# A change to a kernel

A Trainium2 kernel in raw Bass. Each change is traced through the code before it is run; then its result is given, and at the end why.

## The inputs

From the reference program:

~~~python
D_MODEL = 1024
BATCH = 1
SEQ = 2048
DEPTH = 1
CHUNK = 64
N_MIXERS = 3
PLE_DIM = 256
D_FF = 4 * D_MODEL
NORM_EPS = 1e-6
SSM_GROUP = 16
SSM_GROUPS = D_MODEL // SSM_GROUP
SSM_STATE = 64
DT_MIN = 1e-3
DT_MAX = 1e-1
CONV_WIDTH = 3
FOX_HEAD_DIM = 64
FOX_HEADS = D_MODEL // FOX_HEAD_DIM
Q_BLOCK = 128
N_SSM_LAYERS = len(range(0, DEPTH, N_MIXERS))
N_CONV_LAYERS = len(range(1, DEPTH, N_MIXERS))
N_FOX_LAYERS = len(range(2, DEPTH, N_MIXERS))
D_MIX = D_MODEL
EPS = 1e-6
NEG = -1e30
ATT_HEAD_DIM = 64
D_ATT = D_MIX // 4
ATT_HEADS = D_ATT // ATT_HEAD_DIM
ATT_LEFT_CHUNKS = 8
ATT_BAND = (ATT_LEFT_CHUNKS + 1) * CHUNK
MAX_REL = 128
N_REL = 2 * MAX_REL + 1
D_ML = D_MIX // 2
ML_HEADS = 4
ML_HEAD_DIM = D_ML // ML_HEADS
ML_CONV = 4
D_CONV = D_MIX - D_ATT - D_ML
CONV_WIDTH_2 = 31
IN_SIZES = (D_ATT, D_ATT, D_ATT, D_ATT,
            D_ML, D_ML, D_ML, D_ML, D_ML,
            ML_HEADS, ML_HEADS,
            D_CONV, D_CONV, D_CONV)
def setup_inputs(seed=0):
    out = dict(first_inputs(seed))
    for name, value in second_inputs(seed + 1).items():
        if name != "x":
            out[name + "_2"] = value
    return out
def setup_inputs(seed=0):
    import zlib
    import numpy as np
    out = dict(_drawn_inputs(seed))
    spreads = {}
    factors = {'norm_ple': 2.747, 'ssm_lam_re': 8.0, 'ml_b_i_2': 5.173}
    for name, (base, spread) in spreads.items():
        noise = np.random.default_rng([zlib.crc32(name.encode()), seed]).standard_normal(out[name].shape)
        drawn = base * np.exp(spread * noise) if base else spread * noise
        out[name] = __import__('jax').numpy.asarray(drawn.astype(out[name].dtype))
    for name, factor in factors.items():
        out[name] = (out[name] * factor).astype(out[name].dtype)
    return out
~~~

## The kernel

This version passes the check below. Parts that the changes do not touch are left out, as marked.

~~~python
from contextlib import ExitStack
import concourse.bass as bass
from concourse import mybir
ALU = mybir.AluOpType
ACT = mybir.ActivationFunctionType
AX = mybir.AxisListType
F32 = mybir.dt.float32
F32R = mybir.dt.float32r
P = 128
SEQ = 2048
D = 1024
EPS = 1e-6
# ... lines 13 to 31 left out
T = 16
# ... lines 33 to 40 left out
def s5_setup(nc, env, d, ctx):
# ... lines 42 to 50 left out
    rms = sb("s5_rms", [P, T])
# ... lines 52 to 82 left out
    with nc.Block() as block:
# ... lines 84 to 116 left out
        def _(act):
# ... lines 118 to 130 left out
            act.activation(rms[:], ss[:], ACT.Sqrt, scale=1.0 / D, bias=eps[:]).then_inc(rms_sqrt, 1)
# ... lines 132 to 137 left out
        def _(dve):
# ... lines 139 to 209 left out
            then(dve.reciprocal(ss[:], rms[:]))
# ... lines 211 to 537 left out
before = lambda j, by_act: sum(b == by_act for b in BY_ACT[:j])
# ... lines 539 to 1159 left out
def attention(nc, env, d, ctx):
# ... lines 1161 to 1192 left out
    def schedule(engine, stages, extra=None):
        def step(b, par, h, inside):
            for off, stage in stages:
                db, hh = (h + off) // A_HEADS, (h + off) % A_HEADS
                if inside:
                    stage(b + db, (par + db) % 2, hh, KT)
                elif 0 <= b + db < N_QB:
                    stage(b + db, (par + db) % 2, hh, min(b + db + 1, KT))
        for u in range(-2, 6 * A_HEADS):
            step(u // A_HEADS, u // A_HEADS % 2, u % A_HEADS, False)
            if extra:
                extra(u)
        with engine.Fori(3, N_QB // 2 - 1) as b2:
            for par in range(2):
                for h in range(A_HEADS):
                    step(2 * b2 + par, par, h, True)
        for u in range((N_QB - 2) * A_HEADS, N_QB * A_HEADS + 2):
            step(u // A_HEADS, u // A_HEADS % 2, u % A_HEADS, False)
    def need(engine, semaphore, value):
        if not isinstance(value, int) or value > 0:
            engine.wait_ge(semaphore, value)
    with nc.Block() as block:
# ... lines 1215 to 1253 left out
        def _(act):
# ... lines 1255 to 1284 left out
            schedule(act, [(1, weigh), (0, copy)], lambda u: rows.weights(act) if u == ROWS_AT + GateRows.N_SCANS else None)
        @block.vector
        def _(dve):
# ... lines 1288 to 1306 left out
            def scores(b, s, h, nb):
# ... lines 1308 to 1323 left out
            def output(b, s, h, nb):
# ... lines 1325 to 1340 left out
            schedule(dve, [(2, scores), (0, invert), (-1, output), (-2, gate)], extra)
        @block.tensor
        def _(pe):
# ... lines 1344 to 1351 left out
            def scores(b, s, h, nb):
# ... lines 1353 to 1377 left out
            def turn_output(b, s, h, nb):
# ... lines 1379 to 1383 left out
            schedule(pe, [(2, scores), (0, turn), (-1, values), (-2, turn_output)])
# ... lines 1385 to 1390 left out
class GateRows:
# ... lines 1392 to 1419 left out
    def weights(self, act):
# ... lines 1421 to 1469 left out
def mlstm_chunks(nc, env, d, ctx):
# ... lines 1471 to 1479 left out
    sc = sb("m_sc", [P, 2, 4 * H])
# ... lines 1481 to 1504 left out
    names = ("qp sc am dm s kt sd kw num upd c ad den rec h hm sq rn r h2 h3 x om").split()
    S = {n: sem(f"m_{n}_done") for n in names}
    (qp_done, sc_done, am_done, dm_done, s_done, kt_done, sd_done, kw_done, num_done, upd_done, c_done,
     ad_done, den_done, rec_done, h_done, hm_done, sq_done, rn_done, r_done, h2_done, h3_done, x_done, om_done) = S.values()
    ready, va_set, mask_set = sem("m_ready"), sem("m_va_set"), sem("m_mask_set")
    def schedule(engine, stages):
        def step(c, par, inside):
            for off, stage in stages:
                if inside or 0 <= c + off < N_MC:
                    stage(c + off, (par + off) % 2)
        for c in range(-2, 4):
            step(c, c % 2, False)
        with engine.Fori(2, N_MC // 2 - 1) as i:
            for par in range(2):
                step(2 * i + par, par, True)
        for c in range(N_MC - 2, N_MC + 4):
            step(c, c % 2, False)
    with nc.Block() as block:
        @block.sync
        def _(sp):
            for s in range(2):
                sp.sem_inc(st[s], 16)
            sp.dma_start(gain[:], d["ml_gain"]).then_inc(ld_g, 16)
            sp.wait_ge(rows.st, 32)
            def tokens(c):
                return bass.ds(c * MC if isinstance(c, int) else sp.snap(c * MC, min_val=0, max_val=SEQ - MC), MC)
            def load_values(c, s):
                src = d["tm"][tokens(c), 256:256 + M_W].rearrange("p (h n) -> p h n", h=H)
                sp.wait_ge(num_done, c + 1)
                sp.sem_inc(ready, 1)
                sp.wait_ge(upd_done, c + 1)
                sp.sem_inc(ready, 1)
                sp.dma_start(va[:, s, :, 0:P], src).then_inc(va_ld[s], 16)
            def load_keys(c, s):
                src_k, src_q = (d["fm"][M_QK.start + i * H:M_QK.start + (i + 1) * H, :, tokens(c)].rearrange("k p n -> p k n") for i in (1, 0))
                sp.wait_ge(kt_done, c + 1)
                sp.sem_inc(ready, 1)
                sp.dma_start(ks[:, s], src_k).then_inc(kq_ld[s], 16)
                sp.wait_ge(qp_done, c + 1)
                sp.sem_inc(ready, 1)
                sp.dma_start(qr[:, s], src_q).then_inc(kq_ld[s], 16)
            def load_gates(c, s):
                src = d["tm"][tokens(c), 256 + M_W:256 + 3 * M_W]
                sp.wait_ge(h3_done, c + 1)
                sp.sem_inc(ready, 1)
                sp.dma_start(oz[:, s], src).then_inc(oz_ld[s], 16)
            def load_rows(c, s):
                rows = d["rows"][:, :, tokens(c)].partition_broadcast(P)
                sp.wait_ge(am_done, c + 1)
                sp.sem_inc(ready, 1)
                sp.wait_ge(qp_done, c + 1)
                sp.sem_inc(ready, 1)
                sp.dma_start(bc[:, s], rows).then_inc(bc_ld[s], 16)
            def store(c, s):
                dst = d["mixed"][2:2 + H, :, tokens(c)].rearrange("k p n -> p k n")
                sp.wait_ge(om_done, c + 1)
                sp.dma_start(dst, om[:, s]).then_inc(st[s], 16)
            def step(c, par, inside):
                for off, transfer in ((2, load_values), (3, load_keys), (0, load_gates), (4, load_rows), (-3, store)):
                    if inside or 0 <= c + off < N_MC:
                        transfer(c + off, (par + off) % 2)
            for c in range(-4, 4):
                step(c, c % 2, False)
            with sp.Fori(2, N_MC // 2 - 2) as i:
                for par in range(2):
                    step(2 * i + par, par, True)
            for c in range(N_MC - 4, N_MC + 3):
                step(c, c % 2, False)
            for s in range(2):
                sp.wait_ge(st[s], 16 + 16 * (N_MC // 2))
        @block.gpsimd
        def _(pool):
            pool.memset(mask[:], 0.0).then_inc(mask_set, 1)
            pool.wait_ge(mask_set, 1)
            pool.affine_select(out=mask[:], in_=mask[:], compare_op=ALU.is_ge, fill=NEG, base=0,
                               pattern=[[1, MC]], channel_multiplier=-1).then_inc(mask_set, 1)
            pool.sem_inc(qp_done, 2)
            pool.sem_inc(hm_done, 2)
            pool.sem_inc(h3_done, 2)
            pool.wait_ge(tok_done, 3)
            def scalars(c, s):
                pool.wait_ge(kw_done, c + 1)
                pool.wait_ge(den_done, c + 1)
                pool.tensor_copy(sc[:, s, 0:3 * H], tok[:, bass.ds(c, 1)].rearrange("p o n -> p (o n)")).then_inc(sc_done, 1)
                pool.tensor_copy(sc[:, s, 3 * H:], dec[:, :, bass.ds(c, 1)].rearrange("p h o -> p (h o)")).then_inc(sc_done, 1)
            def queries(c, s):
                pool.wait_ge(bc_ld[s], 8 * c + (16 - 8 * s))
                pool.wait_ge(kq_ld[s], 16 * c + (32 - 16 * s))
                pool.wait_ge(num_done, c + 1)
                pool.tensor_tensor(qp[:, s], qr[:, s], bc[:, s, 1], ALU.mult).then_inc(qp_done, 1)
            def gate_o(c, s):
                pool.wait_ge(h_done, c + 2)
                pool.wait_ge(h2_done, c + 1)
                pool.wait_ge(oz_ld[s], 8 * c + (16 - 8 * s))
                pool.tensor_tensor(hm[:, s], hb[:, s], oz[:, s, 0:M_W].rearrange("p (h n) -> p h n", h=H),
                                   ALU.mult).then_inc(hm_done, 1)
            def gate_z(c, s):
                pool.wait_ge(h2_done, c + 3)
                pool.tensor_tensor(hz[:, s], hz[:, s], oz[:, s, M_W:].rearrange("p (h n) -> p h n", h=H),
                                   ALU.mult).then_inc(h3_done, 1)
            schedule(pool, [(1, scalars), (1, queries), (-1, gate_o), (-2, gate_z)])
        @block.scalar
        def _(act):
            act.preload_act_table_set("natural_log_exp_and_others")
            act.sem_inc(dm_done, 2)
            act.sem_inc(kw_done, 2)
            def weights(c, s):
                act.wait_ge(am_done, c + 3)
                act.wait_ge(sc_done, 2 * c + 2)
                act.wait_ge(sd_done, c + 1)
                for h in range(H):
                    step = act.activation(dm[:, s, h], am[:, s, h], ACT.Exp, bias=sc[:, s, h:h + 1])
                step.then_inc(dm_done, 1)
            def weighted_keys(c, s):
                act.wait_ge(kt_done, c + 3)
                act.wait_ge(upd_done, c + 1)
                for h in range(H):
                    step = act.activation(kw[:, s, h], kt_ps[:, h], ACT.Copy, scale=sc[:, s, 2 * H + h:2 * H + h + 1])
                step.then_inc(kw_done, 1)
            def denominators(c, s):
                act.wait_ge(num_done, c + 3)
                act.wait_ge(den_done, c + 1)
                act.activation(two(ad[:, s, :, None]), heads(n_ps)[:, :, :, P:CW], ACT.Abs).then_inc(ad_done, 1)
            def rms(c, s):
                act.wait_ge(hm_done, c + 3)
                for h in range(H):
                    step = act.activation(junk[:, h], hm[:, s, h], ACT.Square, accum_out=ssq[:, s, h:h + 1])
                step.then_inc(sq_done, 1)
                act.wait_ge(sq_done, c + 1)
# ... lines 1634 to 1640 stand in the diff
                dve.sem_inc(S[n], 2)
            dve.memset(va[:, :, :, P:CW], 1.0).then_inc(va_set, 1)
            dve.memset(state[:], 0.0).then_inc(c_done, 1)
            dve.sem_inc(h_done, 1)
            def exponents(c, s):
                dve.wait_ge(bc_ld[s], 8 * c + (16 - 8 * s))
                dve.wait_ge(dm_done, c + 1)
                dve.tensor_tensor(am[:, s], bc[:, s, 0], mask[:, None, :].to_broadcast([P, H, MC]), ALU.add).then_inc(am_done, 1)
            def scores(c, s):
                dve.wait_ge(s_done, c + 1)
                dve.wait_ge(dm_done, c + 3)
                dve.wait_ge(num_done, c + 1)
                dve.scalar_tensor_tensor(sd[:, s], s_ps[s][:], M_SCALE, dm[:, s], ALU.mult, ALU.mult).then_inc(sd_done, 1)
            def quotient(c, s):
                dve.wait_ge(ad_done, c + 1)
                dve.tensor_tensor(dn[:, s], ad[:, s], sc[:, s, H:2 * H], ALU.max).then_inc(den_done, 1)
                dve.wait_ge(den_done, c + 3)
                dve.reciprocal(rc[:, s], dn[:, s]).then_inc(rec_done, 1)
                dve.wait_ge(rec_done, c + 1)
                dve.wait_ge(hm_done, c + 1)
                dve.tensor_tensor(two(hb[:, s]), heads(n_ps)[:, :, :, 0:P],
                                  two(rc[:, s, :, None]).to_broadcast([P, 2, 2, P]), ALU.mult).then_inc(h_done, 1)
            def new_state(c, s):
                dve.wait_ge(upd_done, c + 3)
                dve.wait_ge(sc_done, 2 * c + 2)
                dve.wait_ge(c_done, c + 1)
                for h in range(H):
                    step = dve.scalar_tensor_tensor(state[:, h], state[:, h], sc[:, s, 3 * H + h:3 * H + h + 1], head(u_ps, h),
                                                    ALU.mult, ALU.add)
                step.then_inc(c_done, 1)
            def normalise(c, s):
                dve.wait_ge(r_done, c + 1)
                dve.wait_ge(x_done, c + 1)
                dve.tensor_tensor(hz[:, s], hm[:, s], rr[:, s, :, None].to_broadcast([P, H, P]), ALU.mult).then_inc(h2_done, 1)
            def output(c, s):
                dve.wait_ge(x_done, c + 3)
                dve.wait_ge(st[s], 8 * c + (16 - 8 * s))
                dve.tensor_tensor(om[:, s], x_ps[:], gain[:, :, None].to_broadcast([P, H, MC]), ALU.mult).then_inc(om_done, 1)
            dve.wait_ge(ld_g, 16)
            dve.wait_ge(mask_set, 2)
            dve.wait_ge(turned, 2)
            t = x_ps[:].rearrange("p a b -> p (a b)")[:, 0:3 * H * N_MC].rearrange("p (c n) -> p c n", n=3 * H)
# ... lines 1683 to 1689 stand in the diff
                pe.sem_inc(S[n], 2)
            pe.wait_ge(va_set, 1)
            pe.wait_ge(rows.spread, 1)
            pe.wait_ge(rows.a_done, 7)
            pe.wait_ge(rows.set, 3)
            tok_ps = x_ps[:].rearrange("p a b -> p (a b)")
            for c in range(N_MC):
                for i, r in enumerate((rows.A, rows.C, rows.E)):
                    at = (3 * c + i) * H
                    last = pe.transpose(tok_ps[:, at:at + H], r[:, c * MC:(c + 1) * MC], ident[0:H, 0:H])
            last.then_inc(turned, 1)
            pe.matmul(kt_ps[:].rearrange("p a b -> p (a b)")[:, 0:H * N_MC], rows.one[:], rows.dd[:].rearrange("p h c -> p (h c)"),
                      start=True, stop=True).then_inc(turned, 1)
            pe.wait_ge(tok_done, 3)
            def key_products(c, s):
                pe.wait_ge(kq_ld[s], 16 * c + (32 - 16 * s))
                pe.wait_ge(sd_done, c + 1)
                for h in range(H):
                    last = pe.matmul(s_ps[s][:, h], ks[:, s, h], qr[:, s, h], start=True, stop=True)
                last.then_inc(s_done, 1)
                pe.wait_ge(kw_done, c + 2)
                for h in range(H):
                    last = pe.transpose(kt_ps[:, h], ks[:, s, h], ident[:])
                last.then_inc(kt_done, 1)
            def numerators(c, s):
                pe.wait_ge(va_ld[s], 8 * c + (16 - 8 * s))
                pe.wait_ge(sd_done, c + 3)
                pe.wait_ge(qp_done, c + 3)
                pe.wait_ge(c_done, c + 1)
                pe.wait_ge(h_done, c + 1)
                for h in range(H):
                    pe.matmul(head(n_ps, h), sd[:, s, h], va[:, s, h], start=True, stop=False)
                    last = pe.matmul(head(n_ps, h), qp[:, s, h], state[:, h], start=False, stop=True)
                last.then_inc(num_done, 1)
                pe.wait_ge(kw_done, c + 3)
                for h in range(H):
                    last = pe.matmul(head(u_ps, h), kw[:, s, h], va[:, s, h], start=True, stop=True)
                last.then_inc(upd_done, 1)
            def turn_output(c, s):
                pe.wait_ge(h3_done, c + 3)
                pe.wait_ge(om_done, c) if not isinstance(c, int) or c > 0 else None
# ... lines 1731 to 1737 stand in the diff
OT = P
N_OT = SEQ // OT
def finish(nc, env, d, ctx):
    sb, ps, sem = tools(nc, ctx)
    ident, eps = env["ident"], env["eps"]
    z = sb("cv_z", [P, C_TILES, SEQ])
    acc = sb("cv_acc", [P, C_TILES, SEQ])
    par = sb("cv_par", [P, 2, C_TILES])
    ones = sb("cv_ones", [P, P])
    sq = sb("cv_sq", [P, 2, C_TILES, CN])
    ln, rr = sb("cv_ln", [P, 2, CN]), sb("cv_rr", [P, 2, CN])
    wr = sb("o_wr", [P, 2, D])
    wh, wl = sb("o_wh", [P, KD, D], F32R), sb("o_wl", [P, KD, D], F32R)
    m = sb("o_m", [P, 2, KD, OT])
    mh, ml = sb("o_mh", [P, 2, KD, OT], F32R), sb("o_ml", [P, 2, KD, OT], F32R)
    x = sb("o_x", [P, 2, KD, OT])
    y = sb("o_y", [P, 2, D])
    y_ps = [ps(f"o_y_ps{i}", [P, 2, D // 2]) for i in range(2)]
    x_ps = [ps(f"o_x_ps{i}", [P, 2, D // 2]) for i in range(2)]
    m_ps, v_ps = x_ps
    ld_a, ld_z, ld_p, ones_set, mean, xc_done, sq_done, var, ln_done, r_done, y_norm, s_done, out_done, st_c = (
        sem(f"cv_{n}") for n in ("ld_a ld_z ld_p ones_set mean xc_done sq_done var ln_done r_done y_norm s_done "
                                 "out_done st").split())
    ld_w, ld_m, ld_x, st = ([sem(f"o_{n}{s}") for s in range(2)] for n in ("ld_w", "ld_m", "ld_x", "st"))
    wh_done, wl_done, mh_done, ml_done, y_done, add_done, turned, ready, xs_copied = (
        sem(f"o_{n}") for n in ("wh_done", "wl_done", "mh_done", "ml_done", "y_done", "add_done", "turned", "ready", "xs_copied"))
    with nc.Block() as block:
        @block.sync
        def _(sp):
            for s in range(2):
                sp.sem_inc(st[s], 16)
            sp.dma_start(acc[:], d["cva"].rearrange("k p n -> p k n")).then_inc(ld_a, 16)
            sp.dma_start(par[:], d["cv_par"]).then_inc(ld_p, 16)
            sp.wait_ge(ld_a, 16)
            w = d["w_out"].rearrange("(k p) n -> k p n", p=P)
            for k in range(KD):
                if k >= 2:
                    sp.wait_ge(wl_done, k - 1)
                sp.dma_start(wr[:, k % 2], w[k]).then_inc(ld_w[k % 2], 16)
                if k == 1:
                    sp.dma_start(z[:], d["fm"][C_Z].rearrange("k p n -> p k n")).then_inc(ld_z, 16)
            sp.wait_ge(out_done, C_TILES)
            sp.dma_start(d["mixed"][6:6 + C_TILES].rearrange("k p n -> p k n"), acc[:]).then_inc(st_c, 16)
            sp.wait_ge(st_c, 16)
            def load(c, s):
                at = bass.ds(c * OT if isinstance(c, int) else sp.snap(c * OT, min_val=0, max_val=SEQ - OT), OT)
                src_m, src_x = (d[n][:, :, at].rearrange("k p n -> p k n") for n in ("mixed", "x2"))
                sp.wait_ge(ml_done, c + 1)
                sp.sem_inc(ready, 1)
                sp.dma_start(m[:, s], src_m).then_inc(ld_m[s], 16)
                sp.wait_ge(turned, c + 1)
                sp.sem_inc(ready, 1)
                sp.dma_start(x[:, s], src_x).then_inc(ld_x[s], 16)
            def store(c, s):
                dst = d["out"][bass.ds(c * OT if isinstance(c, int) else sp.snap(c * OT, min_val=0, max_val=SEQ - OT), OT)]
                sp.wait_ge(add_done, c + 1 + 2)
                sp.sem_inc(ready, 1)
                sp.dma_start(dst, y[:, s]).then_inc(st[s], 16)
            for c in range(2):
                load(c, c)
            with sp.Fori(0, N_OT // 2 - 1) as i:
                for s in range(2):
                    load(2 * i + (2 + s), s)
                    store(2 * i + s, s)
            for s in range(2):
                store(N_OT - 2 + s, s)
            for s in range(2):
                sp.wait_ge(st[s], 16 + 16 * (N_OT // 2))
        @block.scalar
        def _(act):
            def square(i):
                act.wait_ge(xc_done, C_TILES * (i + 1))
                if i >= 2:
                    act.wait_ge(var, i - 1)
                act.activation(sq[:, i % 2], acc[:, :, i * CN:(i + 1) * CN], ACT.Square).then_inc(sq_done, 1)
            def weights(k):
                act.wait_ge(ld_w[k % 2], 16 * (k // 2) + 16)
                act.copy(wh[:, k], wr[:, k % 2]).then_inc(wh_done, 1)
            act.preload_act_table_set("natural_log_exp_and_others")
            for i in range(-1, N_CN):
                if i + 1 < N_CN:
                    square(i + 1)
                if i >= 0:
# ... lines 1821 to 1826 left out
                    weights(i)
# ... lines 1828 to 1831 left out
            for k in range(N_CN, KD):
                weights(k)
# ... lines 1834 to 2030 left out
~~~

## The check

Each version is built for the chip and then run in the instruction-level simulator with its race detector on. The run must end, and the outputs must be finite and agree with the reference within bounds. A version can fail by a data race, a semaphore race, a deadlock, NaN or inf, wrong values, a read of memory that it has not written, or a refusal by the build. The simulator fills memory that was never written with NaN and refuses most reads of bytes that still belong to an earlier tile.

## Change 1, to the kernel above

~~~diff
--- before.py
+++ after.py
@@ -1634,7 +1634,7 @@
                 act.activation(ln[:, s], ssq[:, s], ACT.Ln, bias=eps[:], scale=1.0 / P).then_inc(rn_done, 1)
                 act.wait_ge(rn_done, c + 1)
                 act.activation(rr[:, s], ln[:, s], ACT.Exp, scale=-0.5).then_inc(r_done, 1)
-            schedule(act, [(1, weights), (0, denominators), (1, weighted_keys), (-1, rms)])
+            schedule(act, [(1, weights), (1, weighted_keys), (0, denominators), (-1, rms)])
         @block.vector
         def _(dve):
             for n in ("am", "sd", "den", "h2"):
@@ -1683,7 +1683,7 @@
             dve.tensor_copy(tok[:, :, 0:2 * H], t[:, :, 0:2 * H]).then_inc(tok_done, 1)
             dve.tensor_scalar(tok[:, :, 2 * H:], t[:, :, 2 * H:], M_SCALE, None, ALU.mult).then_inc(tok_done, 1)
             dve.tensor_copy(dec[:], kt_ps[:].rearrange("p a b -> p (a b)")[:, 0:H * N_MC].rearrange("p (h c) -> p h c", h=H)).then_inc(tok_done, 1)
-            schedule(dve, [(-2, normalise), (2, exponents), (0, new_state), (0, quotient), (1, scores), (-4, output)])
+            schedule(dve, [(-2, normalise), (2, exponents), (1, scores), (0, quotient), (0, new_state), (-4, output)])
         @block.tensor
         def _(pe):
             for n in ("kt", "num", "upd", "x"):
@@ -1731,7 +1731,7 @@
                 for h in range(H):
                     last = pe.transpose(x_ps[:, h], hz[:, s, h], ident[:])
                 last.then_inc(x_done, 1)
-            schedule(pe, [(0, numerators), (1, key_products), (-3, turn_output)])
+            schedule(pe, [(1, key_products), (0, numerators), (-3, turn_output)])
 C_TILES = 2
 CN = 512
 N_CN = SEQ // CN
~~~

### Trace

1. The hunks, in order.
 - Hunk 1 (ACT): `weighted_keys(c+1)` moves ahead of `denominators(c)`. It touches `kt_ps`, `kw`, `sc`, `n_ps`, `ad`, `kw_done` and `ad_done`.
 - Hunk 2 (DVE): the order becomes `normalise, exponents, scores(c+1), quotient(c), new_state(c), output`; before, it was `new_state, quotient, scores`. It touches `s_ps`, `sd`, `n_ps`, `dn`, `rc`, `hb`, `u_ps`, `state`, `sc`, `sd_done`, `den_done`, `h_done` and `c_done`.
 - Hunk 3 (PE): `key_products(c+1)` moves ahead of `numerators(c)`. It touches `s_ps`, `kt_ps`, `n_ps`, `u_ps`.

2. Semaphore bases. `kt, num, upd, x, am, sd, den, h2, qp, hm, h3, dm, kw` start at 2, so a wait of c+1 means trip c-2, c+2 means trip c-1 and c+3 means trip c. `h_done` and `c_done` start at 1, so c+1 means trip c-1. `s_done`, `ad_done` and `rec_done` start at 0, so c+1 means trip c. `sc_done` rises by 2 per trip.

3. Does hunk 3 deadlock? In step c, `key_products(c+1)` waits `sd_done` c+2, which is scores(c-1), from DVE step c-2. It then waits `kw_done` c+3, which is keys(c), from ACT step c-1. Then `numerators(c)` waits sd(c), qp(c), state(c-1), h(c-1) and kw(c), all from step c-1 on their queues. At c=0 these are trip 0 of the step -1 stages plus the initial increments. Every producer lies in an earlier step.

4. Does hunk 1 deadlock? `weighted_keys(c+1)` waits `kt_done` c+4, which PE now gives first in step c, and `upd_done` c+2, which is upd(c-1). Neither needs `denominators(c)`. That stage waits num(c), which depends only on step c-1. Overwriting `kw[s]` of trip c-1 is closed by `act.wait_ge(upd_done, c + 1)`.

5. Does hunk 2 deadlock? `scores(c+1)` needs s(c+1), dm(c+1) and num(c-1). `weights(c+1)` needs am(c+1) from DVE step c-1, sc(c+1) and sd(c-1). `scalars(c+1)` needs kw(c-1) and den(c-1). `quotient(c)` then needs ad(c), and `new_state(c)` needs upd(c). The order is acyclic. For a middle trip c=10, scores(11) uses keys(11), which SP loads in its step 8.

6. PSUM reuse. `s_ps[s]` for c+1 overwrites trip c-1 after sd(c-1). `n_ps` is guarded by `pe.wait_ge(h_done, c + 1)`. `u_ps` is rewritten only after `pe.wait_ge(c_done, c + 1)`, and `kt_ps` after `pe.wait_ge(kw_done, c + 2)`. `state` is written after upd(c), which PE completes after its numerator matmuls. The accumulating pairs remain intact.

7. The slots of `sc`: who protects a slot while `new_state` reads it? `scalars(c+1)` writes `sc[:, s, 0:3 * H]` and `sc[:, s, 3 * H:]` in the slot of trip c-1. Its guards are `pool.wait_ge(kw_done, c + 1)` and `pool.wait_ge(den_done, c + 1)` with its own argument, meaning kw and den of two trips before. The readers of that slot are `weights`, `weighted_keys`, the first `quotient` instruction (`H:2 * H`) and `new_state` (`3 * H + h`). Formerly `new_state` preceded `quotient` on DVE, whose queue the Trainium skill describes as strict FIFO, so den covered both DVE readers. Now `den_done` rises before `new_state` has issued.

8. First trip by hand. Pool step 1 runs scalars(2) into slot 0, waiting `kw_done` >= 3 (keys(0)) and `den_done` >= 3 (the maximum of quotient(0)). DVE step 0 still has ahead of it the reciprocal, the `hb` multiply with its waits, and then new_state(0), which reads `sc[:, 0, 3 * H + h]`. Pool's preceding work can close nothing: queries(1) waits `num_done` 2, which the initial increment satisfies, and gate_o/gate_z of negative trips are skipped in step 0.

9. Does a later Pool wait close it in the middle? For scalars(11), preceding Pool stages are scalars(10), queries(10) (num(8)), gate_o(8) (h(8)) and gate_z(7). The conflicting reader is new_state(9), after quotient(9); none of these imply it. `c_done` is never waited on by Pool. The last conflict is scalars(N_MC-1) against new_state(N_MC-3), with the same gap.

10. Other slots, briefly. `sd[s]` rewriting is closed by num(c-1), and `ad[s]` by den. `va` loads wait for num and upd, and `ks`/`qr` loads wait for kt and qp, with PE having issued the score matmuls before the transposes.

11. Weighing: no cycle was found. The one fault is the unordered Pool write of `sc[:, s, 3 * H:]` against the DVE read in `new_state` two trips earlier. It exists from trip 0 on every schedule as a missing order, and may also load a decay from the wrong chunk. The race detector should meet it before any output is compared. The forecast is a data race.

Verdict before the run: it fails with a data race (chance of passing: 4 in 100).

### Result

The version failed with a data race.

~~~text
RaceCondition: Single-core race (core 0)
READ(m_sc) without proper synchronization with prior op WRITE(m_sc) which is Pool instruction #726, but this READ is only synchronized with Pool instructions through #723.
Prior Instruction I-12175 :  PL TensorCopy out=[dt.float32@m_sc_set+12:[[32, 128], [1, 4]]] in=[dt.float32@m_dec_set+2:[[64, 128], [16, 4]]]  update:S[m_sc_done]++1
Current Instruction I-12603 : DVE TensorScalarPtr wait:S[m_c_done]>=1 out=[dt.float32@m_state_set:[[516, 128], [1, 129]]] in=[dt.float32@m_state_set:[[516, 128], [1, 129]], dt.float32@m_sc_set+12:[[32, 128], [1, 1]], dt.float32@m_u_ps_set:[[1024, 128], [1, 129]]] op0=AluOpType.mult reverse0=False op1=AluOpType.add reverse1=False apply_transpose=False is_tensor_scalar_addr=False is_scalar_tensor_tensor=True is_tensor_tensor_scan=False negate_second_output=False 
~~~

## Trying a fix

Steps 7 and 8 found it: Pool copy I-12175 is scalars(2), reading m_dec_set+2 and writing m_sc_set+12. DVE read I-12603, waiting m_c_done>=1, is new_state(0) on the same slot. The read is synchronized with Pool only through #723, while the write is #726.

~~~diff
--- before.py
+++ after.py
@@ -1586,4 +1586,5 @@
                 pool.wait_ge(kw_done, c + 1)
                 pool.wait_ge(den_done, c + 1)
+                pool.wait_ge(c_done, c) if not isinstance(c, int) or c > 0 else None
                 pool.tensor_copy(sc[:, s, 0:3 * H], tok[:, bass.ds(c, 1)].rearrange("p o n -> p (o n)")).then_inc(sc_done, 1)
                 pool.tensor_copy(sc[:, s, 3 * H:], dec[:, :, bass.ds(c, 1)].rearrange("p h o -> p (h o)")).then_inc(sc_done, 1)
~~~

The state memset gives `c_done` 1 and new_state(k) raises it to k+2, so scalars(c) waiting for c holds until new_state(c-2). In Pool step c, scalars(c+1) needs new_state(c-1) from DVE step c-1, whose inputs come from Pool stages up to step c-1, so no cycle appears. Later increments follow the counted ones on DVE. The remaining risk is a second race that this one hid, but the other slots recount clean. Chance of passing: 91 in 100.

The patched version passed the check.

The run confirms that the added wait closes the reported race and that no second fault shows in the simulator; the patched version was not run on a chip. It cures the fault and keeps all three new orders. It gives up the overlap of the first copy in `scalars`, into `0:3 * H`, with `new_state`, which reads only from `3 * H` on; the wait could also stand between the two copies.

## Why change 1 failed

The rule is the Trainium skill's overview page's: engines run in parallel and only a semaphore orders them. Before change 1, `new_state` stood ahead of `quotient` on DVE, so `den_done` also covered its read of `sc`. An increment covers no reader queued behind it. The code thus leaves a chip open to the same wrong decay; no chip run is shown.

The trace in hindsight. Step 7 decided it: it found that `den_done` had covered both DVE readers of the slot only through DVE order. Step 8 named the first pair, and the message confirms it.

The patched version fits the no-cycle findings of steps 3 to 5, since it keeps all three new orders and adds one wait. The wrong values that step 11 called possible were not reached, as the detector stopped first; in the first pair they would be hidden, because the state is still zero from its memset. Steps 7 and 8 rested on printed lines alone. That trips 10 and 11 are middle ones rests on `N_MC`, whose line is left out, and the message's step of 16 over `m_dec` bears it out.

To carry over. When stages are reordered on one engine, list every reader of each reused slot and check, for each of them, that the refilling engine still waits for an increment that comes after it; an increment that covered a reader only by queue order stops covering it when that reader moves behind.
